# A change to a kernel

A Trainium2 kernel in Tile. Each change is traced through the code before it is run; then its result is given, and at the end why.

## The inputs

From the reference program:

~~~python
D_MODEL = 1024
BATCH = 1
SEQ = 2048
DEPTH = 1
D_MIX = 2 * D_MODEL
A_HEADS = 16
A_HEAD_DIM = 64
A_WIDTH = A_HEADS * A_HEAD_DIM
A_ROT_DIM = A_HEAD_DIM // 4
DILATED_PATTERNS = ((128, 1), (512, 4), (2048, 16))
MLA_HEADS = 8
MLA_Q_RANK = 256
MLA_KV_RANK = 128
MLA_NOPE_DIM = 64
MLA_ROPE_DIM = 32
MLA_V_DIM = 64
MLA_WIDTH = MLA_HEADS * MLA_V_DIM
N_MEM = 256
MEM_HEADS = 4
MEM_HEAD_DIM = 128
MEM_WIDTH = MEM_HEADS * MEM_HEAD_DIM
ROPE_THETA = 500000.0
Q_BLOCK = 128
NORM_EPS = 1e-5
NEG_INF = -1e30
DEEPNORM_ALPHA = (2 * DEPTH) ** 0.25
DEEPNORM_BETA = (8 * DEPTH) ** -0.25
IN_SPLITS = (A_WIDTH, A_WIDTH, A_WIDTH, A_WIDTH,
             MLA_Q_RANK, MLA_KV_RANK, MLA_ROPE_DIM, MLA_WIDTH,
             MEM_WIDTH, MEM_WIDTH)
D_IN = sum(IN_SPLITS)
kernel_name = "hymba_dilated_mla_memory_deepnorm"
_first_inputs = setup_inputs
_narrow_inputs = setup_inputs
~~~

The reference program's inputs, by name, type and shape:

~~~text
x: float32 [1, 2048, 1024]
mem: float32 [1, 256, 1024]
positions: int32 [1, 2048]
g_emb: float32 [1024]
b_emb: float32 [1024]
w_in: float32 [1, 1024, 6048]
g_cq: float32 [1, 256]
g_ckv: float32 [1, 128]
w_uq: float32 [1, 256, 768]
w_ukv: float32 [1, 128, 1024]
w_mem_kv: float32 [1, 1024, 1024]
g_out_a: float32 [1, 1024]
g_out_b: float32 [1, 512]
g_out_m: float32 [1, 512]
w_out: float32 [1, 2048, 1024]
g_post: float32 [1, 1024]
b_post: float32 [1, 1024]
~~~

## The kernel

This version passes the check below. Parts that the changes do not touch are left out, as marked.

~~~python
import math
from collections import deque
from contextlib import ExitStack
import concourse.bass as bass
import concourse.tile as tile
from concourse import mybir
from concourse.masks import make_identity
from concourse._compat import with_exitstack
F32 = mybir.dt.float32
F32R = mybir.dt.float32r
F16 = mybir.dt.float16
BF16 = mybir.dt.bfloat16
# ... lines 13 to 18 left out
S, D, P = 2048, 1024, 128
NT, NCH, NQ = S // P, D // P, S // 512
AH, AE = 16, 64
BH, BR = 8, 32
# ... lines 23 to 36 left out
def two_pi_parts():
    import numpy as np
    parts, rest = [], 2.0 * math.pi
    for bits in (8, 8, 8):
        e = math.floor(math.log2(rest))
        q = 2.0 ** (e - bits + 1)
        v = math.floor(rest / q) * q
        parts.append(v)
        rest -= v
    parts.append(float(np.float32(rest)))
    return parts
@with_exitstack
def tile_layer(ctx: ExitStack, tc: tile.TileContext, x, mem, pos, invf, sgn, g_embT, b_embT, g_emb, b_emb, w_in,
               g_cqT, g_ckvT, w_uq, w_ukv, w_mkv, g_outT, w_out, g_post, b_post, out):
    nc = tc.nc
    dram = ctx.enter_context(tc.tile_pool(name="dram", bufs=1, space=DRAM))
    cpool = ctx.enter_context(tc.tile_pool(name="const", bufs=1))
    banks = {}
    def psum(stack, **kinds):
        for kind, (bufs, width) in kinds.items():
            pool = stack.enter_context(tc.tile_pool(name="ps_" + kind, bufs=bufs, space=PSUM, reuse_waits="tile"))
# ... lines 58 to 63 left out
    def ps_x(dt=F32):
        return bank("x", dt)
# ... lines 66 to 80 left out
    gate_d = scratch("gate_d", [NT * P, S])
# ... lines 82 to 86 left out
    mqh_d = scratch("mqh_d", [BH, 96, S])
    mql_d = scratch("mql_d", [BH, 96, S])
    mkh_d = scratch("mkh_d", [BH, 64, S])
    mkl_d = scratch("mkl_d", [BH, 64, S])
    krh_d = scratch("krh_d", [32, S])
    krl_d = scratch("krl_d", [32, S])
    vb_d = scratch("vb_d", [BH // 2, S, 258], F16)
    un_b = scratch("un_b", [1, BH * 64], BF16)
    ob_d = scratch("ob_d", [S, BH * 64])
    om_d = scratch("om_d", [S, MH * P])
    h_d = scratch("h_d", [S, D])
# ... lines 98 to 106 left out
    stats = cpool.tile([P, 2, NT], F32, name="stats")
# ... lines 108 to 110 left out
    def rsqrt(pool, dst, var, tag, bufs=2):
# ... lines 112 to 144 left out
    def paced(idle, rate):
        calls = [0]
        def between():
            calls[0] += 1
            k = calls[0] - idle
            if k > 0:
                for _ in range(int(k * rate) - int((k - 1) * rate)):
# ... lines 152 to 158 left out
    def split_weights(pool, src, n, tag="w", raws=1):
        raw = pool.tile([P, n], F32, tag=tag + "r", bufs=raws, name="w_raw")
        nc.sync.dma_start(out=raw, in_=src)
        wh = pool.tile([P, n], F32, tag=tag + "h", name="w_h")
        nc.scalar.copy(R(wh[:]), raw)
        wl = pool.tile([P, n], F32, tag=tag + "l", name="w_l")
        nc.gpsimd.tensor_tensor(out=R(wl[:]), in0=raw, in1=wh, op=ALU.subtract)
        return wh, wl
    def value_block(vpool, chunks, vnat, unscale_row, dst, vt_bufs=1, both=False):
# ... lines 168 to 191 left out
        def turn(half, src, o):
            def go():
                pt = ps_x(F16)
                for i in range(8):
                    t = half * 8 + i
                    nc.tensor.transpose(pt[:, i * P:(i + 1) * P], src[:, t * P:(t + 1) * P], ident_h)
                vo, pv = vnat[:, half * 8:half * 8 + 8, :, o:o + 64], pt[:].rearrange("p (t h e) -> p t h e", t=8, h=2)
                if both and o == 0:
                    nc.vector.tensor_copy(vo, pv)
                else:
                    nc.scalar.copy(vo, pv)
                if half == 1 and o and dst is not None:
                    dst_t = dst.rearrange("(t p) c -> p t c", p=P)
                    nc.sync.dma_start(out=dst_t[:, 0:NT], in_=vnat[:].rearrange("p t h c -> p t (h c)"))
                    nc.sync.dma_start(out=dst_t[:, NT:], in_=vnat[:, 0:WRAP // P].rearrange("p t h c -> p t (h c)"))
            return go
        return [turn(half, src, o) for half in range(2) for src, o in ((vh, 0), (vl, 65))]
    early = ExitStack()
    sets, msets, vsets = [None, None], [None, None], [None, None]
    with ExitStack() as p1:
        psum(p1, mm=(3, 1), x=(3, 1), o=(2, 1))
        wpool = p1.enter_context(tc.tile_pool(name="w1", bufs=2, reuse_waits="tile"))
        gz = p1.enter_context(tc.tile_pool(name="gz", bufs=2, reuse_waits="tile"))
        gO = gz.tile([P, NT], F32, bufs=1, name="gO")
        nc.sync.dma_start(out=gO, in_=g_outT)
        hpools = [p1.enter_context(ExitStack()) for n in range(NQ)]
        hc = [st.enter_context(tc.tile_pool(name=f"hT{n}", bufs=1)).tile([P, 2, NCH, 512], F32, name=f"hT{n}") for n, st in enumerate(hpools)]
# ... lines 219 to 223 left out
        def norm_in(p0, g):
            ts = slice(2 * g, 2 * g + 2)
            xs, mvs = [], p0.tile([P, 2, 2], F32, tag="mv", bufs=2, name="mv")
            for i in range(2):
                t = 2 * g + i
                xt = p0.tile([P, D], F32, tag="xt", bufs=6, name="xt")
                nc.sync.dma_start(out=xt, in_=x[t * P:(t + 1) * P, :])
                layer_stats(p0, xt, mvs[:, i, :])
                xs.append(xt)
# ... lines 233 to 239 left out
            for c in range(0, NCH, 2):
                pt = ps_x()
# ... lines 242 to 250 left out
        def weights(b):
            wh, wl = split_weights(wpool, w_in[b], D)
# ... lines 253 to 288 left out
        def tables():
            with tc.tile_pool(name="tg", bufs=1, reuse_waits="tile", side="right") as p0:
# ... lines 291 to 300 left out
                for which, turn in ((0, 0.25), (1, 0.0)):
                    k0 = p0.tile([P, 384], F32, tag="tk", bufs=2, name="k0")
                    nc.vector.tensor_scalar(out=k0, in0=ang, scalar1=1.0 / (2.0 * math.pi), scalar2=turn, op0=ALU.mult, op1=ALU.add)
                    k1 = p0.tile([P, 384], F32, tag="tk", bufs=2, name="k1")
                    nc.vector.tensor_scalar(out=k1, in0=k0, scalar1=MAGIC, scalar2=None, op0=ALU.add)
                    k2 = p0.tile([P, 384], F32, tag="tk", bufs=2, name="k2")
                    nc.vector.tensor_scalar(out=k2, in0=k1, scalar1=-MAGIC, scalar2=None, op0=ALU.add)
                    r = ang
                    for i, c in enumerate(two_pi_parts()):
                        r2 = p0.tile([P, 384], F32, tag="tr", bufs=2, name="r2")
                        nc.vector.scalar_tensor_tensor(out=r2, in0=k2, scalar=-c, in1=r, op0=ALU.mult, op1=ALU.add)
                        r = r2
                    r3 = p0.tile([P, 384], F32, tag="tr", bufs=2, name="r3")
                    nc.vector.tensor_scalar(out=r3, in0=r, scalar1=math.pi * 2 * turn, scalar2=None, op0=ALU.add)
# ... lines 315 to 326 left out
        def rotary(is_q):
# ... lines 328 to 330 left out
            for n in range(NQ):
                tb = []
                for which in range(2):
                    t = ro.tile([P, 512], F32, tag=f"trg{which}", name="trg")
                    nc.sync.dma_start(out=t, in_=AP(trig_d[which], n * 512, [[0, 16], [S, 8], [1, 512]]))
                    tb.append(t)
# ... lines 337 to 348 left out
        with tc.tile_pool(name="sk", bufs=2, reuse_waits="tile", side="right") as sk:
            with tc.tile_pool(name="p0", bufs=1, side="right") as p0:
# ... lines 351 to 366 left out
            with tc.tile_pool(name="ro", bufs=1, reuse_waits="tile", side="right") as ro:
                rotary(False)
                with tc.tile_pool(name="sl", bufs=2, reuse_waits="tile", side="right") as sl:
                    plain(True, range(2, 8))
                    rotary(True)
        p1.enter_context(in_order())
# ... lines 373 to 382 left out
        with tc.tile_pool(name="va", bufs=2, reuse_waits="tile", side="right") as va:
            vn = [va.tile([P, NT, 2, 129], F16, bufs=1, name=f"va_n{i}") for i in range(2)]
            for t in vn:
                nc.vector.memset(t[:, :, :, 64:65], 1.0)
            ge, be = row(va, g_emb, D, "ge"), row(va, b_emb, D, "be")
            def natural(t):
                ht = va.tile([P, D], F32, tag="hn", bufs=2, name="hn")
# ... lines 390 to 403 left out
        with tc.tile_pool(name="gm", bufs=2, reuse_waits="tile", side="right") as gm:
# ... lines 405 to 417 left out
            def maxima(pair):
# ... lines 419 to 423 left out
                for e in range(2):
# ... lines 425 to 427 left out
                    for t in range(16):
                        a, b = max(0, 8 * t - 4), min(128, 8 * t + 12)
                        z = a - (8 * t - 4)
                        jobs.append((q[:, t * P:(t + 1) * P], kr[:, :, a:b], wm1[:, :, z:z + b - a]))
                    for c in range(4):
                        for t in range(4):
# ... lines 434 to 436 left out
                            jobs.append((q[:, st:st + 509:4], kr[:, c:c + 13:4, a:b], wm2[:, :, z:z + b - a]))
                    for r in range(16):
                        jobs.append((q[:, r:r + 2033:16], kr[:, r:r + 1, :], wm3))
                    for i in range(0, 48, 2):
                        ps = ps_x()
                        views = []
                        for k, (lhs, rhs, msk) in enumerate(jobs[i:i + 2]):
# ... lines 444 to 446 left out
                            views.append((o, msk, n))
                        for k, (o, msk, n) in enumerate(views):
# ... lines 449 to 452 left out
                        yield
                pt = ps_x()
# ... lines 455 to 459 left out
            fill.extend([None] * 24 + [lambda: next(all_steps, None)] * (AH * 24 + AH // 2))
# ... lines 461 to 464 left out
        def memory_kv(p0):
# ... lines 466 to 468 left out
            for i in range(2):
                t = p0.tile([P, D], F32, tag="mwr", name="memr")
                nc.sync.dma_start(out=t, in_=mem[i * P:(i + 1) * P, :])
                mt.append(t)
            def turn_mem(c):
                pt = ps_x()
# ... lines 475 to 480 left out
            def finish(b, ps):
# ... lines 482 to 489 left out
                def turn():
                    pt = ps_x()
                    for i in range(2):
                        nc.tensor.transpose(pt[:, i * P:(i + 1) * P], vt[:, i * P:(i + 1) * P], ident)
                    pv = pt[:, 0:256].rearrange("p (k e) -> p k e", k=2)
                    nc.scalar.copy(R(t[:, :, 0:P]), pv)
                    nc.vector.tensor_tensor(out=R(t[:, :, P:2 * P]), in0=pv, in1=t[:, :, 0:P], op=ALU.subtract)
                    nc.sync.dma_start(out=mkv_d[b], in_=t)
                fill.insert(2, turn)
            def block(b):
                got = {}
                def weigh():
                    wh, wl = split_weights(p0, w_mkv[b], D, "mw", 2)
                    got["w"] = wh[:].rearrange("p (c f) -> p c f", c=NCH), wl[:].rearrange("p (c f) -> p c f", c=NCH)
                def part(i):
# ... lines 505 to 507 left out
                    for c in range(2 * i, 2 * i + 2):
                        for j, (a, m) in enumerate(((wh, memh), (wh, meml), (wl, memh))):
# ... lines 510 to 518 left out
            for i, (_, parts) in enumerate(blocks):
# ... lines 520 to 524 left out
        with tc.tile_pool(name="pm", bufs=2, reuse_waits="tile", side="right") as pm:
            fill.extend(memory_kv(pm))
            m1 = pm.tile([P, 256], F32, bufs=1, name="m1")
            m2 = pm.tile([P, 256], F32, bufs=1, name="m2")
            m3 = pm.tile([P, 256], F32, bufs=1, name="m3")
            for h in range(AH):
                ph = slice(8 * h, 8 * h + 8)
                nc.sync.dma_start(out=m1[ph, :], in_=AP(mraw[h], 0, [[256, 8], [1, 256]]))
# ... lines 533 to 536 left out
            nc.vector.tensor_tensor(out=mxv, in0=m1[:].rearrange("p (j a c) -> p a c j", a=4, c=4),
# ... lines 538 to 547 left out
        with tc.tile_pool(name="ma", bufs=2, reuse_waits="tile", side="right") as ma:
            scale = P ** -0.5
            def memory_chunk(h, n, kk, mv, qh, ql):
# ... lines 551 to 555 left out
                def scores(i):
                    qs = slice(i * P, (i + 1) * P)
                    sc = ps_x()
# ... lines 559 to 567 left out
                def turn(i):
                    qs = slice(i * P, (i + 1) * P)
                    pt = ps_x()
                    for k in range(2):
                        nc.tensor.transpose(pt[:, k * P:(k + 1) * P], prs[i][:, k * P:(k + 1) * P], ident)
                    pv = pt[:, 0:256].rearrange("p (k q) -> p k q", k=2)
                    nc.scalar.copy(R(pth[:, :, qs]), pv)
                    nc.vector.tensor_tensor(out=R(ptl[:, :, qs]), in0=pv, in1=pth[:, :, qs], op=ALU.subtract)
# ... lines 576 to 587 left out
                def at(f, i):
                    return lambda: f(i)
                S_, T_, V_ = ([at(f, i) for i in range(4)] for f in (scores, turn, values))
                before = late[:]
                late[:] = V_
                return [None, before[0], before[1], None, S_[0], before[2], S_[1], before[3], S_[2], T_[0], S_[3], T_[1],
                        None, T_[2], None, T_[3]]
            late = [None] * 4
# ... lines 596 to 608 left out
            fill.extend(late)
            drain()
        with tc.tile_pool(name="cl", bufs=2, reuse_waits="tile", side="right") as cl:
# ... lines 612 to 617 left out
            for blocks, width, gain, dst in (((0, 1), 256, gq, (cqh_d, cql_d)), ((2,), 128, gk, (ckh_d, ckl_d))):
                ws = [weights(B_C + b) for b in blocks]
                def norm(n, raw, sqs, blocks=blocks, width=width, gain=gain, dst=dst):
                    c = slice(n * 512, (n + 1) * 512)
                    pss = ps_x()
                    for i, sq in enumerate(sqs):
# ... lines 624 to 628 left out
                    for i in range(len(blocks)):
                        cn = cl.tile([P, 512], F32, tag="cn", bufs=1, name="cn")
                        nc.vector.scalar_tensor_tensor(out=cn, in0=raw[i], scalar=gain[:, i:i + 1], in1=rs, op0=ALU.mult, op1=ALU.mult)
# ... lines 632 to 637 left out
                for n in range(NQ):
                    raw, sqs = [], []
                    for i, w in enumerate(ws):
# ... lines 641 to 645 left out
                        raw.append(cr)
                        sqs.append(sq)
                    fill.extend([None] * 3 + [lambda n=n, raw=raw, sqs=sqs, norm=norm: norm(n, raw, sqs)])
# ... lines 649 to 651 left out
            def bounds():
                pt = ps_x()
# ... lines 654 to 666 left out
            fill.append(bounds)
            drain()
        with tc.tile_pool(name="kr", bufs=2, reuse_waits="tile", side="right") as cl:
# ... lines 670 to 672 left out
            for n in range(NQ):
                c = slice(n * 512, (n + 1) * 512)
                tb = []
                for which in range(2):
                    t = cl.tile([64, 512], F32, tag=f"kt{which}", bufs=1, name="kt")
                    nc.sync.dma_start(out=t, in_=AP(trig_d[which], 8 * S + n * 512, [[0, 4], [S, 16], [1, 512]]))
                    tb.append(t)
# ... lines 680 to 682 left out
                t2 = cl.tile([32, 512], F32, tag="k2", bufs=1, name="k2")
# ... lines 684 to 694 left out
        def head_set(pool, wrap=0):
            return [pool.tile([P, S + w], F32, name=f"hq{i}") for i, w in enumerate((wrap, 0, 0, wrap))]
# ... lines 697 to 718 left out
        if True:
            with tc.tile_pool(name="up", bufs=2, side="right", reuse_waits="tile") as up:
                def all_weights(src, n, blocks, name):
                    hi = up.tile([P, blocks, n], F32, bufs=1, name=name + "h")
                    lo = up.tile([P, blocks, n], F32, bufs=1, name=name + "l")
                    for b in range(blocks):
                        raw = up.tile([P, 256], F32, tag="wr", name="w_raw")
                        nc.sync.dma_start(out=raw[:, 0:n], in_=src[b])
                        nc.scalar.copy(R(hi[:, b, :]), raw[:, 0:n])
                        nc.gpsimd.tensor_tensor(out=R(lo[:, b, :]), in0=raw[:, 0:n], in1=hi[:, b, :], op=ALU.subtract)
# ... lines 729 to 741 left out
                def up_chunk(n):
                    c = slice(n * 512, (n + 1) * 512)
                    lat = {}
                    def load():
                        cq = up.tile([P, 4, 512], F32, tag="cq", bufs=1, name="cq")
                        ck = up.tile([P, 2, 512], F32, tag="ck", bufs=1, name="ck")
                        for i, d in enumerate((cqh_d, cql_d)):
# ... lines 749 to 755 left out
                    def up_q(b):
                        ps = ps_x()
# ... lines 758 to 760 left out
                    def up_kv(b):
                        ps = ps_x()
# ... lines 763 to 788 left out
                    def turn(b):
                        pt = bank("o", F16)
                        vnat = vn[b % 2]
                        for k, src in enumerate(lat["v", b]):
                            for i in range(4):
                                nc.tensor.transpose(pt[:, (4 * k + i) * P:(4 * k + i + 1) * P], src[:, i * P:(i + 1) * P], ident_h)
                        pv = pt[:].rearrange("p (k t h e) -> p k t h e", k=2, t=4, h=2)
                        nc.scalar.copy(vnat[:, :, :, 0:64], pv[:, 0])
                        nc.vector.tensor_copy(vnat[:, :, :, 65:129], pv[:, 1])
                        nc.sync.dma_start(out=vb_d[b][c, :].rearrange("(t p) c -> p t c", p=P), in_=vnat[:].rearrange("p t h c -> p t (h c)"))
                    def at(f, i):
                        return lambda: f(i)
                    q, k, v, t = ([at(f, b) for b in range(4)] for f in (queries, keys, values, turn))
                    return [load] + [None] * 4 + [q[0], None, q[1], q[2], None, q[3], at(rope, 0), at(rope, 1), v[0], k[0], t[0],
# ... lines 803 to 810 left out
            s0 = early.enter_context(ExitStack())
            sets[0] = head_set(s0.enter_context(tc.tile_pool(name="s0", bufs=1, side="right")), WRAP)
            load_head(0)
            two = [(g, weights(B_G + g)) for g in (14, 15)]
            for n in (3, 0, 1, 2):
                for g, w in two:
                    gate_chunk(g, w, n, step)
                if n == 3:
                    hpools[3].close()
                    vs0 = early.enter_context(ExitStack())
                    vsets[0] = value_set(vs0.enter_context(tc.tile_pool(name="vs0", bufs=1, side="right")))
# ... lines 822 to 836 left out
    def attend(po, items):
        n = len(items)
        for i, (ph, pl, v) in enumerate(items):
# ... lines 840 to 842 left out
    class Pipeline:
# ... lines 844 to 846 left out
        def push(self, scores, values):
            finish = scores()
            if len(self.wait) == self.AHEAD:
                self.pop()
            self.wait.append((values, finish()))
        def pop(self):
            values, got = self.wait.popleft()
            values(got)
# ... lines 855 to 857 left out
    hq = ctx.enter_context(tc.tile_pool(name="hq", bufs=1))
    class Head:
        def __init__(self, h):
            self.qh, self.ql, self.kl, self.kh = msets[h % 2]
            nc.gpsimd.memset(self.kh[96:97, :], 1.0)
            nc.sync.dma_start(out=self.qh[0:96, :], in_=mqh_d[h])
            nc.sync.dma_start(out=self.kh[0:64, :], in_=mkh_d[h])
            nc.sync.dma_start(out=self.kh[64:96, :], in_=krh_d)
            nc.sync.dma_start(out=self.ql[0:96, :], in_=mql_d[h])
            nc.sync.dma_start(out=self.kl[0:64, :], in_=mkl_d[h])
            nc.sync.dma_start(out=self.kl[64:96, :], in_=krl_d)
            self.mc = None
            heads[h] = self
        def product(self, ps, t, n):
            if t % 4 == 0 and n == 0:
                self.mc = hq.tile([P, 4, NQ], F32, tag="lmc", name="lmc")
            nc.tensor.matmul(ps, R(self.qh[0:96, t * P:(t + 1) * P]), R(self.kh[0:96, n * 512:(n + 1) * 512]), start=True, stop=True)
        def max_step(self, m, i):
            t, n = 4 * m + i // NQ, i % NQ
            ps = ps_x()
            self.product(ps, t, n)
            nc.vector.tensor_reduce(out=self.mc[:, t % 4, n:n + 1], in_=ps, axis=AX.X, op=ALU.max)
        def max_end(self):
            self.mx = hq.tile([P, 4], F32, tag="lmx", name="lmx")
            nc.vector.tensor_reduce(out=self.mx, in_=self.mc, axis=AX.X, op=ALU.max)
        def max_turn(self, m, pt):
            mx = self.mx
            nc.tensor.transpose(pt[0:4, 0:P], mx, ident)
            mr = hq.tile([4, P], F32, tag="lmr", name="lmr")
            nc.scalar.activation(R(mr[:]), pt[0:4, 0:P], AF.Copy, scale=-1.0)
            nc.sync.dma_start(out=self.qh[96:97, m * 512:(m + 1) * 512], in_=mr)
    heads = {}
    late = ctx.enter_context(ExitStack())
    m0 = late.enter_context(ExitStack())
    lv = []
    def load_lv(pair):
        nc.sync.dma_start(out=lv[pair % 2][:].rearrange("p (t c) -> p t c", c=258), in_=vb_d[pair].rearrange("(t p) c -> p t c", p=P))
    def latent_units(h):
        def begin():
            if h in (1, 3, 5):
                load_lv((h + 1) // 2)
            if h + 1 < BH:
                Head(h + 1)
            if h == 2:
                for t, src in rows4:
                    nc.sync.dma_start(out=t, in_=AP(src, 0, [[0, P], [1, t.shape[1]]]))
        vp = lv[h // 2 % 2][:].rearrange("p (t h c) -> p t h c", h=2, c=129)
        cur = heads[h]
        e = h % 2
        acc = {}
        def unit(n, k2):
            c = slice(n * 512, (n + 1) * 512)
            early = h == n == 0 and k2 < 2
            def scores():
                ps = bank("s")
                for i in range(2):
                    kc = slice((2 * k2 + i) * P, (2 * k2 + i + 1) * P)
                    b = ps[:, 512 * i:512 * i + 512]
                    nc.tensor.matmul(b, R(cur.kh[0:97, kc]), R(cur.qh[0:97, c]), start=True, stop=False)
                    nc.tensor.matmul(b, R(cur.kh[0:96, kc]), R(cur.ql[0:96, c]), start=False, stop=False)
                    nc.tensor.matmul(b, R(cur.kl[0:96, kc]), R(cur.qh[0:96, c]), start=False, stop=True)
                    if i == 0 and ended:
                        last = ended.pop()
# ... lines 921 to 928 stand in the diff
            def values(pp):
                if k2 == 0:
                    acc[n] = ps_o()
                po = acc[n]
                for j in range(2):
                    v = vp[:, 2 * k2 + j, e, :]
                    for i in range(4):
                        o = po[:, 65 * i:65 * i + 65]
                        ph, pl = cut(pp, 4 * j + i)
                        nc.tensor.matmul(o, ph, v[:, 0:65], start=(k2 == 0 and j == 0 and i == 0), stop=False, skip_group_check=True)
                        nc.tensor.matmul(o[:, 0:64], ph, v[:, 65:129], start=False, stop=False, skip_group_check=True)
                        nc.tensor.matmul(o, pl, v[:, 0:65], start=False, stop=(k2 == 7 and j == 1 and i == 3), skip_group_check=True)
                if k2 == 7:
                    pv = po[:, 0:260].rearrange("p (i c) -> p i c", c=65)
                    so = la.tile([P, 4, 64], F32, tag="lso", bufs=1, name="lso")
                    rd = la.tile([P, 4, 1], F32, tag="lrd", name="lrd")
                    nc.vector.reciprocal(rd, pv[:, :, 64:65])
                    nc.vector.tensor_tensor(out=so, in0=pv[:, :, 0:64],
                                            in1=rd[:].to_broadcast([P, 4, 64]), op=ALU.mult)
                    nc.sync.dma_start(out=ob_d[512 * n:512 * n + 512, h * 64:h * 64 + 64].rearrange("(t p) c -> p t c", p=P), in_=so)
            return scores, values
        for n in range(NQ):
            for k2 in range(8):
                if (n, k2) == (0, 0 if h else 2):
                    begin()
                if h < 5 and n in (1, 2):
                    if k2 == 0:
                        raws.append(load_raw(la, len(woh), 1))
                    if k2 == 6:
                        high(wo0, raws.pop())
                yield unit(n, k2)
    def all_heads():
        for h in range(BH):
            yield from latent_units(h)
    def maxima_ahead():
        for h in range(BH):
            for m in range(NQ):
                for i in range(16):
                    if 64 * h + 16 * m + i >= 16:
                        heads[h].max_step(m, i)
                        if i == 15:
                            heads[h].max_end()
                            ended.append((heads[h], m))
                        yield
    lo_turn = [0]
# ... lines 974 to 980 stand in the diff
    p3, ps3 = ctx.enter_context(ExitStack()), ExitStack()
    if True:
        psum(ps3, s=(3, 2))
        sets[1] = head_set(p3.enter_context(tc.tile_pool(name="s1", bufs=1)), WRAP)
        vs1 = p3.enter_context(tc.tile_pool(name="vs1", bufs=1))
        vsets[1] = value_set(vs1)
        da = p3.enter_context(tc.tile_pool(name="da", bufs=2, reuse_waits="tile"))
        def mask_tile(name):
            t = da.tile([P, 512], BF16, bufs=1, name=name)
            nc.gpsimd.memset(t, 0.0)
            return t
        def keep(t, c0, shape, coef, base, cm):
            v = t[:, c0:c0 + shape[0] * shape[1]].rearrange("p (a b) -> p a b", a=shape[0])
            nc.gpsimd.affine_select(out=v, in_=v, pattern=[[coef[0], shape[0]], [coef[1], shape[1]]], base=base,
                                    channel_multiplier=cm, compare_op=ALU.is_ge, fill=NEG)
        masks = {}
        for pat, shape, coef in ((1, (16, 8), (1, 16)), (2, (4, 32), (1, 4))):
            neg = (-coef[0], -coef[1])
            inner = mask_tile(f"in{pat}")
            edge = mask_tile(f"ed{pat}")
            for c0 in (0, 256):
                keep(inner, c0, shape, coef, 0, -1)
                keep(inner, c0 + 128, shape, neg, 0, 1)
            keep(edge, 0, shape, neg, 0, 1)
            keep(edge, 0, shape, (0, 0), -64, 1)
            keep(edge, 128, shape, coef, 0, -1)
            keep(edge, 128, shape, (0, 0), 63, -1)
            keep(edge, 256, shape, coef, 0, -1)
            keep(edge, 384, shape, neg, 0, 1)
            masks[pat] = (inner, edge)
        diag = mask_tile("diag")
        for r in range(4):
            keep(diag, r * P, (1, P), (0, 1), 64, -1)
            keep(diag, r * P, (1, P), (0, -1), 64, 1)
        LO, HI, PIECES = (1, 5, 8), (0, 2, 4, 6, 8), {4: (0, 4), 5: (1, 5), 6: (2, 6), 7: (3, 7)}
        def engines(u):
            return nc.gpsimd if u in LO else nc.vector, nc.vector if u in HI else None
        W, STB = AH * 65, (2, 2, 1)
        stage = [[da.tile([P, 16, 130], F32, bufs=1, name=f"so{g}_{i}") for i in range(STB[g])] for g in range(3)]
        def store(pair, g, st):
            if g == 2:
                nc.sync.dma_start(out=AP(oa_d[2], 130 * pair, [[16 * W, P], [W, 16], [1, 130]]), in_=st)
                return
            if g == 0:
                nc.sync.dma_start(out=AP(oa_d[0], 130 * pair, [[W, P], [P * W, 16], [1, 130]]), in_=st)
                return
            for a in range(4):
                nc.sync.dma_start(out=AP(oa_d[1], 16 * a * W + 130 * pair, [[64 * W, 32], [W, 16], [1, 130]]), in_=st[32 * a:32 * a + 32])
        class Out:
            def __init__(self, pair, e, g):
                self.pair, self.e, self.g, self.stage, self.n, self.po, self.lo = pair, e, g, stage[g][pair % STB[g]], 0, None, 0
            def add(self, items):
                if self.po is None:
                    self.po, self.lo = ps_o(), self.n
                s = self.n - self.lo
                attend(self.po[:, 65 * s:65 * s + 65], items)
                self.n += 1
                if s == 5 or self.n == 16:
# ... lines 1039 to 1044 left out
        def head_units(pair, e, vals):
# ... lines 1046 to 1048 left out
            def score(u, two):
                ps = bank("s")
                for i, (blocks, mask) in enumerate(two):
# ... lines 1052 to 1072 left out
            def unit1(u):
                def scores():
                    return score(u, [first1 if u == 0 else two1(4 * u), two1(4 * u + 2)])
                def values(pp):
                    if u == 0:
                        kp = []
                        for i, t in enumerate(pp):
                            c = da.tile([P, P], F16, tag=f"kp{i}", name="kp")
                            nc.gpsimd.tensor_copy(c, t[:, P:2 * P])
                            kp.append(c)
# ... lines 1083 to 1115 left out
                        out3.add([(*cut(pp, i), v3[:, 8 * g + i, ve])])
                return scores, values
            for u in range(4):
                yield unit1(u)
            for c in range(4):
                yield unit2(c)
            for g in range(2):
                yield unit3(g)
        def all_units():
            vals = vals0
            for h in range(AH):
                if h % 2 and h + 1 < AH:
                    following = load_values(h // 2 + 1)
                units = head_units(h // 2, h % 2, vals)
                if h == 0:
                    ones_rows(sets[1])
                if h + 1 < AH:
                    load_head(h + 1)
                    for i, unit in enumerate(units):
                        yield unit
                        for piece in PIECES.get(i, ()):
                            repeat_parts(h + 1, piece)
                        if h + 2 == AH and i == 4:
                            vs0.close()
                    if h + 2 == AH:
                        s0.close()
                else:
                    lvp = late.enter_context(tc.tile_pool(name="lv", bufs=1, side="right"))
                    lv.extend(lvp.tile([P, NT * 258], F16, name=f"lv{i}") for i in range(2))
                    msets[0] = head_set(m0.enter_context(tc.tile_pool(name="m0", bufs=1, side="right")))
                    head = Head(0)
                    load_lv(0)
                    for i, unit in enumerate(units):
                        yield unit
                        if i in MAXU:
                            max_tile(head, MAXU.index(i))
                if h % 2 and h + 1 < AH:
                    vals = following
        def max_tile(head, t):
            for n in (0, 2):
                ps = bank("s")
                for i in range(2):
                    head.product(ps[:, 512 * i:512 * i + 512], t, n + i)
                nc.vector.tensor_reduce(out=head.mc[:, t % 4, n:n + 2], in_=ps[:].rearrange("p (i k) -> p i k", i=2), axis=AX.X, op=ALU.max)
            if t == 3:
                head.max_end()
        MAXU = (3, 5, 7, 8)
        EALL = mybir.EngineType.SP, mybir.EngineType.Activation, mybir.EngineType.DVE, mybir.EngineType.Pool
        with in_order(*EALL):
            for unit in all_units():
                pipe.push(*unit)
            heads[0].max_turn(0, bank("s"))
            early_pairs = [[lv[1][:, W2 * i:W2 * i + W2] for i in (2 * k, 2 * k + 1)] for k in range(2)]
            ps3.close()
            psum(ctx, s=(2, 2), x=(2, 1))
            for _ in range(2):
                pipe.push(*next(mla))
            pipe.pop()
# ... lines 1174 to 1179 stand in the diff
        gp, bp, ua, ub = (t for t, src in rows4)
        wo0 = p4.enter_context(tc.tile_pool(name="wo0", bufs=1))
        woh = []
        wol = []
        ys = [[wo0.tile([P, 2 * D], F32, name=f"y{i}_0") for i in "hl"]]
        finals = {}
        def load_raw(pool, c, bufs=2):
            raw = pool.tile([P, D], F32, tag="wo_raw", bufs=bufs, name="wo_raw")
            nc.sync.dma_start(out=raw, in_=w_out[c * P:(c + 1) * P, :])
            return raw
        def high(pool, raw):
            woh.append(pool.tile([P, D], F32, name=f"woh{len(woh)}"))
            nc.scalar.copy(R(woh[-1][:]), raw)
        def low(pool, raw, engine):
            c = len(wol)
            wol.append(pool.tile([P, D], F32, name=f"wol{c}"))
            engine.tensor_tensor(out=R(wol[c][:]), in0=raw, in1=woh[c], op=ALU.subtract)
        y_of, gates = {}, {}
        def load_gate(t, gt):
            gates[t] = gt
            nc.sync.dma_start(out=gt.rearrange("p (c s) -> p c s", c=NT),
                              in_=gate_d[:, t * P:(t + 1) * P].rearrange("(c p) s -> p c s", p=P))
        def prepare(t):
            rows = slice(t * P, (t + 1) * P)
            oa = fp.tile([P, 2, AH, 65], F32, tag="oa", name="oa")
            W = AH * 65
# ... lines 1206 to 1215 stand in the diff
            yield
            nc.gpsimd.tensor_tensor(out=oa[:, 0], in0=oa[:, 0], in1=oa[:, 1], op=ALU.add)
            nc.sync.dma_start(out=oa[:, 1], in_=oa_d[2, rows, :].rearrange("p (h c) -> p h c", c=65))
            yield
            nc.vector.tensor_tensor(out=oa[:, 0], in0=oa[:, 0], in1=oa[:, 1], op=ALU.add)
            rd = fp.tile([P, AH, 1], F32, tag="rd", name="rd")
# ... lines 1222 to 1233 stand in the diff
            ss = fp.tile([P, 4], F32, tag="ss", bufs=2, name="ss")
            groups = ((0, 1024), (1024, 1536), (1536, 2048))
# ... lines 1236 to 1246 stand in the diff
            for i in range(4):
                k = 4 * q + i
                nc.tensor.transpose(pt[:, i * P:(i + 1) * P], y_of[t][:, k * P:(k + 1) * P], ident)
            c = slice(512 * q, 512 * q + 512)
            yh, yl = ys[t % 2]
            y = y_of[t][:, c]
            nc.vector.tensor_tensor(out=y, in0=pt, in1=gates[t][:, c], op=ALU.mult)
            nc.scalar.copy(R(yh[:, c]), y)
            nc.vector.tensor_tensor(out=R(yl[:, c]), in0=y, in1=yh[:, c], op=ALU.subtract)
        sums, done = {}, {(t, n): 0 for t in range(NT) for n in range(2)}
        def sums_of(t):
            if t not in sums:
                both = bank("s") if 0 < t < NT - 1 else None
                sums[t] = (both[:, 0:512], both[:, 512:1024]) if both is not None else (ps_x()[:], ps_x()[:])
            return sums[t]
        def products(t, halves, count=1):
            po, (yh, yl) = sums_of(t), ys[t % 2]
            for _ in range(count):
                k = done[t, halves[0]]
                kc = slice(k * P, (k + 1) * P)
                for i, (a, w) in enumerate(((yh, woh[k]), (yh, wol[k]), (yl, woh[k]))):
                    for n in halves:
                        nc.tensor.matmul(po[n], R(a[:, kc]), R(w[:, n * 512:(n + 1) * 512]), start=(k == 0 and i == 0),
# ... lines 1270 to 1311 stand in the diff
                    c = slice(n * 512, (n + 1) * 512)
                    nc.vector.scalar_tensor_tensor(out=r[:, c], in0=r[:, c], scalar=ALPHA, in1=sums_of(t)[n], op0=ALU.mult, op1=ALU.add)
                    nc.vector.bn_stats(bs[:, n, :], r[:, c])
                if t < NT - 1:
                    for k in range(done[t, 0], NT):
                        if k in TURNS:
                            turn(t + 1, TURNS.index(k), ps_o())
                        products(t, (0, 1))
                    residual(0)
                    residual(1)
                else:
                    for n in range(2):
                        products(t, (n,), NT)
                        residual(n)
                nc.vector.bn_aggr(mv, bs)
                rr = fp.tile([P, 1], F32, tag="rrf", name="rrf")
                rsqrt(fp, rr, mv[:, 1:2], "rg")
                for n, engine in ((0, nc.gpsimd if t < NT - 1 else nc.vector), (1, nc.gpsimd)):
                    c = slice(n * 512, (n + 1) * 512)
                    nc.vector.tensor_scalar(out=r[:, c], in0=r[:, c], scalar1=mv[:, 0:1], scalar2=rr, op0=ALU.subtract, op1=ALU.mult)
                    engine.tensor_tensor(out=r[:, c], in0=r[:, c], in1=gp[:, c], op=ALU.mult)
                    engine.tensor_tensor(out=r[:, c], in0=r[:, c], in1=bp[:, c], op=ALU.add)
                nc.sync.dma_start(out=out[t * P:(t + 1) * P, :], in_=r)
_OUT = ((S, D), "float32")
def layouts(inp):
    import numpy as np
    f = {k: np.asarray(v) for k, v in inp.items()}
    w = f["w_in"][0]
    cols = []
    for base in (0, 1024):
        for d8 in range(8):
            cols += [base + 64 * h + 8 * d8 + i for h in range(16) for i in range(8)]
    cols += list(range(3072, 4096)) + list(range(4512, 5024)) + list(range(5536, 6048))
    cols += list(range(2048, 3072)) + list(range(5024, 5536)) + list(range(4096, 4480))
    k1, k2 = list(range(4480, 4496)), list(range(4496, 4512))
    cols += (k1 + k2 + k2 + k1) * 2
    def blocks(a):
        r, c = a.shape
        return np.ascontiguousarray(a.reshape(r // P, P, c // P, P).transpose(2, 1, 0, 3).reshape(c // P, P, r))
    uq = [96 * h + i for h in range(8) for i in range(64)]
    uq += [96 * h + 64 + i for h in range(8) for i in range(16)] + [96 * h + 80 + i for h in range(8) for i in range(16)]
    ukv = [128 * h + i for h in range(8) for i in range(64)] + [128 * h + 64 + i for h in range(8) for i in range(64)]
    def columns(v):
        return np.ascontiguousarray(v.reshape(-1, P).T)
    f8 = (THETA ** (-(np.arange(0, 16, 2) / 16.0))).astype(np.float32)
    f16 = (THETA ** (-(np.arange(0, 32, 2) / 32.0))).astype(np.float32)
    sgn = np.ones((P, 1), np.float32)
    sgn[32:48] = -1.0
    return {
        "x": np.ascontiguousarray(f["x"][0]),
        "mem": np.ascontiguousarray(f["mem"][0]),
        "pos": np.ascontiguousarray(f["positions"].reshape(1, S)),
        "invf": np.ascontiguousarray(np.stack([np.repeat(f8, 16), np.repeat(f16, 8)], 1)),
        "sgn": sgn,
        "g_embT": columns(f["g_emb"]),
        "b_embT": columns(f["b_emb"]),
        "g_emb": f["g_emb"].reshape(1, D),
        "b_emb": f["b_emb"].reshape(1, D),
# ... lines 1370 to 1377 left out
        "g_post": f["g_post"].reshape(1, D),
        "b_post": f["b_post"].reshape(1, D),
    }
def kernel(**inputs):
# ... lines 1382 to 1386 left out
    args = [nc.dram_tensor(f"in_{n}_dram", a.shape, mybir.dt.from_np(a.dtype), kind="ExternalInput").ap() for n, a in arrays.items()]
    shape, dtype = _OUT
    args.append(nc.dram_tensor("out_0_dram", shape, mybir.dt.from_np(np.dtype(dtype)), kind="ExternalOutput").ap())
    with tile.TileContext(nc, schedule_with_timeline_sim=True) as tc:
        tile_layer(tc, *args)
    r = run_bass_kernel_spmd(nc, [{f"in_{n}_dram": a for n, a in arrays.items()}], core_ids=[0])
    return r.results[0]["out_0_dram"].reshape(1, S, D)
~~~

## The check

Each version is built for the chip and then run in the instruction-level simulator with its race detector on. The run must end, and the outputs must be finite and agree with the reference within bounds. A version can fail by a data race, a semaphore race, a deadlock, NaN or inf, wrong values, a read of memory that it has not written, or a refusal by the build. The simulator fills memory that was never written with NaN and refuses most reads of bytes that still belong to an earlier tile. Tile gives a tile its slot at its first write; tiles of one tag take their slots in the order in which the code first writes them, while other ready work may be reordered; a deadlock over slots is found when the kernel is built.

## Change 1, to the kernel above

~~~diff
--- before.py
+++ after.py
@@ -921,8 +921,8 @@
                         last[0].max_turn(last[1], ps_x())
                 for _ in range(3 if h == n == 0 and 2 <= k2 < 6 else 2):
                     next(ahead, None)
-                if h == BH - 1:
-                    last_head(n, k2)
+                for f in planned.get((h, n, k2), ()):
+                    f()
                 if early:
                     return lambda: probabilities(da, ps, 96 ** -0.5, lo_eng(), pair=early_pairs[k2])
                 return lambda: probabilities(la, ps, 96 ** -0.5, lo_eng(), bufs=(3, 5))
@@ -974,7 +974,7 @@
     def lo_eng():
         lo_turn[0] += 1
         return nc.gpsimd if lo_turn[0] % 3 == 0 else nc.vector
-    raws = []
+    raws, planned = [], {}
     ended = []
     ahead, mla = maxima_ahead(), all_heads()
     psum(ctx, o=(2, 1))
@@ -1174,6 +1174,8 @@
         p3.close()
     with ExitStack() as p4:
         EARLY, TURNS = 10, (11, 12, 13, 14)
+        PREPS = ((6,3,0),(6,3,3),(6,3,5),(6,3,7),(7,1,4),(7,1,6),(7,1,7),(7,2,0),(7,2,1)), ((7,3,0),(7,3,3),(7,3,4),(7,3,5),(7,3,6),(7,3,6))
+        TURN0 = ((7, 2, 2), (7, 2, 4), (7, 2, 6), (7, 2, 7))
         fp = p4.enter_context(tc.tile_pool(name="fin", bufs=1, reuse_waits="tile"))
         rows4 = [(fp.tile([P, n], dt, name=name), src) for src, n, name, dt in
                  ((g_post, D, "gp", F32), (b_post, D, "bp", F32), (un_a, D, "ua", BF16), (un_b, 512, "ub", BF16))]
@@ -1206,10 +1208,10 @@
             nc.sync.dma_start(out=oa[:, 0], in_=AP(oa_d[0], t * P * W, [[W, 8], [8 * W, 16], [1, W]]))
             nc.sync.dma_start(out=oa[:, 1], in_=AP(oa_d[1], (512 * (t % 4) + t // 4) * W, [[64 * W, 8], [4 * W, 16], [1, W]]))
             y = y_of[t] = lv[0][:].bitcast(F32)[:, 0:2 * D]
-            if t:
+            if t > 1:
                 nc.sync.dma_start(out=y[:, 1024:1536], in_=ob_d[rows, :])
             nc.sync.dma_start(out=y[:, 1536:2048], in_=om_d[rows, :])
-            if t:
+            if t > 1:
                 load_gate(t, lv[1][:].bitcast(F32)[:, 0:2 * D])
             ht = finals[t] = fp.tile([P, D], F32, tag="ht", bufs=2, name="ht")
             nc.sync.dma_start(out=ht, in_=h_d[rows, :])
@@ -1222,12 +1224,13 @@
             nc.vector.reciprocal(rd, oa[:, 0, :, 64:65])
             ya = y[:, 0:1024].rearrange("p (h e) -> p h e", h=AH)
             nc.vector.tensor_tensor(out=ya, in0=oa[:, 0, :, 0:64], in1=rd[:].to_broadcast([P, AH, 64]), op=ALU.mult)
-            if t == 0:
+            if t <= 1:
                 oa = fp.tile([P, 2, AH, 65], F32, tag="oa", name="oa")
-                load_gate(0, oa[:].rearrange("p g h c -> p (g h c)")[:, 0:2 * D])
+                load_gate(t, oa[:].rearrange("p g h c -> p (g h c)")[:, 0:2 * D])
+            yield
             nc.gpsimd.tensor_tensor(out=y[:, 0:1024], in0=y[:, 0:1024], in1=ua, op=ALU.mult)
             yield
-            if t == 0:
+            if t <= 1:
                 nc.sync.dma_start(out=y[:, 1024:1536], in_=ob_d[rows, :])
             yield
             nc.gpsimd.tensor_tensor(out=y[:, 1024:1536], in0=y[:, 1024:1536], in1=ub, op=ALU.mult)
@@ -1236,11 +1239,14 @@
             junk = fp.tile([P, D], BF16, tag="junk", name="junk")
             for g, (a, b) in enumerate(groups):
                 nc.scalar.activation(junk[:, 0:b - a], y[:, a:b], AF.Square, accum_out=ss[:, g:g + 1])
+                if g != 1:
+                    yield
             ms = fp.tile([P, 3], F32, tag="ms", bufs=2, name="ms")
             nc.vector.tensor_scalar(out=ms[:, 0:1], in0=ss[:, 0:1], scalar1=1.0 / 1024, scalar2=None, op0=ALU.mult)
             nc.vector.tensor_scalar(out=ms[:, 1:3], in0=ss[:, 1:3], scalar1=1.0 / 512, scalar2=None, op0=ALU.mult)
             rs = fp.tile([P, 3], F32, tag="rsg", bufs=2, name="rsg")
             rsqrt(fp, rs, ms, "rf")
+            yield
             for g, (a, b) in enumerate(groups):
                 nc.vector.tensor_scalar(out=y[:, a:b], in0=y[:, a:b], scalar1=rs[:, g:g + 1], scalar2=None, op0=ALU.mult)
         def turn(t, q, pt):
@@ -1270,42 +1276,51 @@
                                          stop=(k == NT - 1 and i == 2))
                 for n in halves:
                     done[t, n] = k + 1
-        la_pool = ExitStack()
-        msets[1] = head_set(la_pool.enter_context(tc.tile_pool(name="m1", bufs=1)))
+        m1, la_pool = ExitStack(), ExitStack()
         la = la_pool.enter_context(tc.tile_pool(name="la", bufs=2, reuse_waits="tile"))
-        w0, prep, PREP = [], prepare(0), ((0, 2), (0, 7), (1, 2), (1, 4), (1, 7))
-        def last_head(n, k2):
-            if n == 0 and k2 == 0:
-                m0.close()
-                w0.append(late.enter_context(tc.tile_pool(name="wl0", bufs=1, side="right")))
-            if n in (0, 2):
-                if k2 % 2 == 0:
-                    w0.append(load_raw(la, len(wol), 1))
-                else:
-                    low(w0[0], w0.pop(), nc.gpsimd if len(wol) % 2 else nc.vector)
-            if (n, k2) in PREP:
-                next(prep, None)
-            if n == 3 and k2 in (0, 2, 4, 6):
-                turn(0, k2 // 2, ps_x())
+        msets[1] = head_set(m1.enter_context(tc.tile_pool(name="m1", bufs=1)))
+        w0, waiting, prep = [], [], [prepare(0), prepare(1)]
+        def low_pool():
+            m0.close()
+            w0.append(late.enter_context(tc.tile_pool(name="wl0", bufs=1, side="right")))
+        def next_low(load):
+            if waiting:
+                low(w0[0], waiting.pop(), nc.gpsimd)
+            if load:
+                waiting.append(load_raw(la, len(wol), 1))
+        def plan(at, f, *args):
+            planned.setdefault(at, []).append(lambda: f(*args))
+        plan((7, 0, 0), low_pool)
+        for i in range(9):
+            plan((7, i // 4, 2 * (i % 4)), next_low, i < 8)
+        for t, ats in enumerate(PREPS):
+            for at in ats:
+                plan(at, next, prep[t], None)
+        for q in range(4):
+            plan(TURN0[q], lambda q: turn(0, q, ps_x()), q)
         with in_order(*EALL):
             for unit in mla:
                 pipe.push(*unit)
+            m1.close()
+            wr_pool = late.enter_context(ExitStack())
+            wr = wr_pool.enter_context(tc.tile_pool(name="wr", bufs=1, side="right"))
+            raws = [load_raw(wr, c, 4) for c in range(8, 12)]
             while pipe.wait:
                 products(0, (0, 1), 1)
                 pipe.pop()
         la_pool.close()
         with in_order(), tc.tile_pool(name="wo1", bufs=1) as rest, ExitStack() as tail:
-            with tc.tile_pool(name="wr", bufs=1) as wr:
-                for c in range(8, NT):
-                    raw = load_raw(wr, c, 4)
-                    if c >= EARLY:
-                        high(rest, raw)
-                    low(rest, raw, nc.gpsimd if c in (9, 12, 15) else nc.vector)
+            for c in range(8, NT):
+                raw = raws.pop(0) if raws else load_raw(wr, c, 4)
+                if c >= EARLY:
+                    high(rest, raw)
+                low(rest, raw, nc.gpsimd if c in (9, 12, 15) else nc.vector)
+            wr_pool.close()
             yp = tail.enter_context(tc.tile_pool(name="y1", bufs=1))
             ys.append([yp.tile([P, 2 * D], F32, name=f"y{i}_1") for i in "hl"])
             for t in range(NT):
                 if t + 1 < NT:
-                    for _ in prepare(t + 1):
+                    for _ in prep[1] if t == 0 else prepare(t + 1):
                         pass
                 r, mv, bs = finals.pop(t), fp.tile([P, 2], F32, tag="mvf", name="mvf"), fp.tile([P, 2, 6], F32, tag="bs", name="bs")
                 def residual(n):
~~~

### Trace

1. Hunks in order.
 - `scores()` runs `planned.get((h, n, k2), ())` instead of `last_head`.
 - `planned = {}` is created beside `raws`.
 - `PREPS` and `TURN0` are the new unit schedules.
 - `prepare`: tiles 0 and 1 now take the late `ob_d` load and put their gate in a second `oa` tile. Three yields are added.
 - Pools: `la` opens before `m1`, and `m1` gets its own stack. `low_pool`, `next_low` and `plan` appear. `wr` moves to the right side and opens before the last pops, with four `w_out` loads.
 - Tail: `raws.pop(0)`, `wr_pool.close()` before `y1`, and `prep[1]` finished at t = 0.

2. Names. The first two `next(mla)` pushes run before `PREPS` exists, but `planned` is defined with `raws` ahead of them, and `.get` returns `()`. `plan` binds `f` and `args` as parameters, so no loop variable is captured late. `next` gets the default `None`, so exhaustion raises nothing. `m1` was a tile inside the closed `pm` block, used there immediately. Rebinding `raws` happens after every `raws.pop()` of heads 0 to 4.

3. Does the number of yields match `PREPS`? The segments of `prepare` are:
 - 1: loads of `oa`, `om_d` and `ht`.
 - 2: Pool add and the `oa_d[2]` load.
 - 3: second add, reciprocal, `ya`, gate load.
 - 4: times `ua`.
 - 5: `ob_d` load.
 - 6: times `ub`, square of group 0.
 - 7: squares of groups 1 and 2.
 - 8: `ms`, `rsqrt`.
 - 9: scaling by `rs`.

 `PREPS[0]` has nine entries, so segment 9 is issued at (7,2,1). The first turn is at (7,2,2), so all of y is normalised before it is transposed. `PREPS[1]` has six; segments 7 to 9 run in `for _ in prep[1] if t == 0 else prepare(t + 1)`, which parses as a conditional iterable, before any `turn(1, ...)`.

4. Is `lv[0]` free at (6,3,0)? `vp = lv[h // 2 % 2]`: heads 4 and 5 use `lv[0]`, heads 6 and 7 use `lv[1]`. `load_lv` fires at h = 1, 3, 5 for pairs 1, 2, 3; pair 3 goes to `lv[1]`. Head 5's last values were popped 24 units or so before (6,3,0), allowing for the queue depth. So nothing later reads `lv[0]` as values. The view has 4128/2 = 2064 fp32 columns, and 2048 are used.

5. Both y_0 and y_1 are `lv[0]`. Does tile 1 overwrite tile 0 too early? `prepare(1)` first writes at (7,3,0), `y[:, 1536:2048]`. The last reader of y_0 is `turn(0, 3)` at (7,2,7), whose copy to `yh` and subtract to `yl` are already traced. The DMA is therefore ordered behind them as a write after reads. `products(0, ...)` later reads only `ys[0]`.

6. Tag `oa`, one slot. First-write order: oa of tile 0 at (6,3,0), gate 0 at (6,3,5), oa of tile 1 at (7,3,0), gate 1 at (7,3,4), oa of tile 2 at t = 1. Gate 0 is released by the DVE multiply of `turn(0, 3)` at (7,2,7), before the next first write. Gate 1 is read by the turns of tile 1 inside t = 0, before `prepare(2)`. No writer stands before its predecessor's last reader, so the in-order queues form no slot cycle. Gate width 2·16·65 = 2080 covers 2048. `ht` has two buffers: `finals[2]` is allocated in t = 1, after r of tile 0 is stored.

7. Why not `lv[1]` for gate 1? Head 7 still reads it. `if t > 1: load_gate(t, lv[1]...)` first runs for t = 2 in loop trip t = 1, after `while pipe.wait` has drained. That closes.

8. `ob_d` rows. Tile 0 reads rows 0–127 of all heads at (7,1,4), and head 7 writes them in the values of (7,0,7). Unit index 12 against 7: the store is traced first if at most four units wait. `AHEAD` is in left-out lines, but the old `PREP` placed the fourth segment, the same load, also at (1,4), in the same spot of `scores()`. The ordering is identical. Tile 1 (rows 128–255, chunk 0 again) reads at (7,3,6), later still. For t > 1 everything is stored.

9. `next_low` by hand. i = 0 at (7,0,0): `low_pool` first, nothing waiting, load row block 0. i = 1 at (7,0,2): `low` makes `wol[0]`, then loads block 1, since `len(wol)` is 1. i = 4 at (7,1,0): `wol[3]`, load 4. i = 8 at (7,2,0): `wol[7]`, no load. Eight tiles result, and `woh` has ten from heads 0 to 4. The one-slot `wo_raw` is always consumed by the earlier Pool subtract before the next DMA. Pool reads and writes SBUF only.

10. `m0.close()` at (7,0,0): are head 6's maxima done? There are 496 steps; after unit index u about 2(u+1)+4 are done. At u = 224 that is 454, which is global step 470, beyond 448. Head 6's scores ended at (6,3,7). So `msets[0]` is dead. Head 7's own maxima run to u = 245, i.e. (7,2,5), and its last `max_turn` comes at (7,2,6).

11. This makes the turns at (7,2,2) to (7,2,7) share the two `x` banks with max steps. Each `ps_x()` tile is read by DVE ops traced right beside it, and none is held open. `sums_of(0)` takes both `x` banks only in the final pops, after every turn and max. No bank is waited on by its own holder.

12. Pools. Left order is `wo0`, `la`, `m1`; `m1.close()` precedes `la_pool.close()`, so the stack is popped in order. Right order is `lv`, `wl0`, `wr`; `wr` is closed while on top. Space: `m1` frees 4·2048·4 = 32 KiB and `wr` takes 16 KiB. Later `wo1` (14 tiles, 56 KiB) plus `wr` equals the old pair, and `y1` comes after `wr` closes as before.

13. Could the early `wr` loads deadlock? They may wait for head 7's score matmuls if they land on `m1` bytes. All those scores and their `probabilities` are traced by the pushes before `m1.close()`; the remaining pops need `la`, `lv` and the `o` banks. The SP store of `lso` comes behind the loads, but no score waits for it. No cycle.

14. Swapping `la` and `m1` moves `Head(1)`'s tiles onto other old `p3` bytes, perhaps those of `da`. The early units' `da` work is traced before `begin()` at (0,0,2), so this costs at most a delay. The internals of `probabilities` are left out.

15. Tail: c = 8, 9 use `woh[8]`, `woh[9]` and produce `wol[8]`, `wol[9]`; c = 10, 11 first call `high`; c = 12 on load into freed `wr` slots. The drained pops use only the first few k, all already present.

16. Forecast: no fault found. The riskiest access is y_1 written into `lv[0]` at (7,3,0); `TURN0` ending at (7, 2, 7) closes it. What remains is a build-time slot or space surprise from the reordered pools. A pass is expected.

Verdict before the run: it passes the check (chance of passing: 83 in 100).

### Result

The version passed the check.

## Why change 1 passed

A near version produced NaN or inf:

~~~text
NonfiniteError: ob_d_83 has 8192 nan elements, 12.5%
~~~

From that version to this one:

~~~diff
--- before.py
+++ after.py
@@ -1175,5 +1175,5 @@
     with ExitStack() as p4:
         EARLY, TURNS = 10, (11, 12, 13, 14)
-        PREPS = ((6,3,0),(6,3,3),(6,3,5),(6,3,7),(7,0,5),(7,1,4),(7,1,6),(7,1,7),(7,2,0),(7,2,1)), ((7,3,0),(7,3,3),(7,3,4),(7,3,5),(7,3,6),(7,3,6))
+        PREPS = ((6,3,0),(6,3,3),(6,3,5),(6,3,7),(7,1,4),(7,1,6),(7,1,7),(7,2,0),(7,2,1)), ((7,3,0),(7,3,3),(7,3,4),(7,3,5),(7,3,6),(7,3,6))
         TURN0 = ((7, 2, 2), (7, 2, 4), (7, 2, 6), (7, 2, 7))
         fp = p4.enter_context(tc.tile_pool(name="fin", bufs=1, reuse_waits="tile"))
~~~

The place that the near version broke is the `ob_d` load of tile 0. Segment 5 of `prepare(0)` issues `y[:, 1024:1536]` from `ob_d[rows, :]`, so the fifth entry of `PREPS[0]`, `(7,1,4)`, fixes when it is traced. Head 7's columns for rows 0–127 are stored in `values` at `k2 == 7` of chunk 0, when unit (7,0,7) is popped. `scores()` of unit 12 runs after unit 7's values if `AHEAD` is at most 4. That constant is left out, but the old `PREP` put the same load at the same unit.

The near version had an extra `(7,0,5)` as fifth entry. The load was then traced at unit 5, before unit 7 had even been scored, whatever `AHEAD` is. The message fits: 128 rows times 512 columns is 65536, and 8192, or 12.5%, is 128 times 64, the columns of one head. It does not name the head; by the code it is head 7, the only one whose store was still to come.

The deciding rule comes from the code and the simulator's NaN fill: a load traced before its store gets no dependency on it, so the scratch must be stored earlier in trace order. A chip would then read whatever DRAM held (not run).

The trace in hindsight. Step 8 decided it: "Unit index 12 against 7", with the proviso that at most four units wait. Recounting gives the same: at the scores of unit u, values are popped up to u − 1 − `AHEAD`. Step 3's nine segments, which fix that the load is the fifth entry, also recount correctly. Step 11 has one false detail: the `ps_x()` tile of `max_turn` is read by `nc.scalar.activation`, not by DVE ops; it too is read right away, so the step's conclusion stands. Step 16 named y_1 in `lv[0]` as the riskiest access, while the access that the near run broke is the `ob_d` load. Step 8 rested on the left-out `AHEAD`, closed by the old `PREP`; step 14 on the left-out `probabilities`. The pass settles both in the simulator, and step 16's doubt about slots or space at build.

To carry over. When yields are added to a generator that a table of times advances, recount which segment each entry runs, and check that every scratch load still comes after the last store to its rows in trace order, pipeline delay included.
